# A change to a kernel

A Trainium2 kernel in Tile for eight cores. Each change is traced through the code before it is run; then its result is given, and at the end why.

## The inputs

From the reference program:

~~~python
D_MODEL = 1024
BATCH = 1
SEQ = 512
DEPTH = 2
N_MIXERS = 2
N_GLA_LAYERS = (DEPTH + 1) // 2
N_ATTN_LAYERS = DEPTH // 2
GRID_W = 64
GLA_HEADS = 4
GLA_KEY_DIM = D_MODEL // 2
GLA_VAL_DIM = D_MODEL
GLA_DK = GLA_KEY_DIM // GLA_HEADS
GLA_DV = GLA_VAL_DIM // GLA_HEADS
GLA_GATE_RANK = 16
GLA_GATE_NORMALIZER = 16.0
GLA_CHUNK = 64
GLA_IN_DIM = 2 * GLA_KEY_DIM + 2 * GLA_VAL_DIM + 2 * GLA_GATE_RANK
ATTN_HEAD_DIM = 128
ATTN_Q_HEADS = D_MODEL // ATTN_HEAD_DIM
ATTN_KV_HEADS = 2
ATTN_GROUP = ATTN_Q_HEADS // ATTN_KV_HEADS
ATTN_QKV_DIM = (ATTN_Q_HEADS + 2 * ATTN_KV_HEADS) * ATTN_HEAD_DIM
QUERY_BLOCK = 128
ROPE_THETA = 10000.0
ROPE_PAIRS_PER_AXIS = ATTN_HEAD_DIM // 4
D_FF = 2816
CONV_WIDTH = 3
NORM_EPS = 1e-6
kernel_name = 'hybrid_gla_gqa2drope_convffn_encoder'
_drawn_inputs = setup_float32
def setup_float32(seed: int = 0) -> dict:
    key = jax.random.key(0)
    ks = jax.random.split(key, 20)
    nrm = lambda k, shape, s: jax.random.normal(k, shape, jnp.float32) * s
    NG, NA = N_GLA_LAYERS, N_ATTN_LAYERS
    return {
        'x': nrm(ks[0], (BATCH, SEQ, D_MODEL), 1.0),
        'norm_mix': 1.0 + nrm(ks[1], (DEPTH, D_MODEL), 0.01),
        'norm_ffn': 1.0 + nrm(ks[2], (DEPTH, D_MODEL), 0.01),
        'gla_w_in': nrm(ks[3], (NG, D_MODEL, GLA_IN_DIM), D_MODEL ** -0.5),
        'gla_w_gate_up_f': nrm(ks[4], (NG, GLA_GATE_RANK, GLA_KEY_DIM), GLA_GATE_RANK ** -0.5),
        'gla_b_gate_f': nrm(ks[5], (NG, GLA_KEY_DIM), 0.1),
        'gla_w_gate_up_b': nrm(ks[6], (NG, GLA_GATE_RANK, GLA_KEY_DIM), GLA_GATE_RANK ** -0.5),
        'gla_b_gate_b': nrm(ks[7], (NG, GLA_KEY_DIM), 0.1),
        'gla_norm': 1.0 + nrm(ks[8], (NG, GLA_DV), 0.01),
        'gla_w_out': nrm(ks[9], (NG, GLA_VAL_DIM, D_MODEL), GLA_VAL_DIM ** -0.5),
        'attn_w_qkv': nrm(ks[10], (NA, D_MODEL, ATTN_QKV_DIM), D_MODEL ** -0.5),
        'attn_q_norm': 1.0 + nrm(ks[11], (NA, ATTN_HEAD_DIM), 0.01),
        'attn_k_norm': 1.0 + nrm(ks[12], (NA, ATTN_HEAD_DIM), 0.01),
        'attn_w_out': nrm(ks[13], (NA, ATTN_Q_HEADS * ATTN_HEAD_DIM, D_MODEL),
                          (ATTN_Q_HEADS * ATTN_HEAD_DIM) ** -0.5),
        'ffn_w_up': nrm(ks[14], (DEPTH, D_MODEL, 2 * D_FF), D_MODEL ** -0.5),
        'ffn_w_conv': nrm(ks[15], (DEPTH, CONV_WIDTH, 2 * D_FF), CONV_WIDTH ** -0.5),
        'ffn_b_conv': nrm(ks[16], (DEPTH, 2 * D_FF), 0.01),
        'ffn_w_down': nrm(ks[17], (DEPTH, D_FF, D_MODEL), D_FF ** -0.5),
    }
def setup_float32(seed=0):
    import zlib
    import numpy as np
    out = dict(_drawn_inputs(seed))
    spreads = {}
    factors = {'norm_mix': 4.313,
     'norm_ffn': 5.795,
     'gla_b_gate_f': 2.853,
     'gla_b_gate_b': 2.903,
     'gla_norm': 8.0,
     'attn_q_norm': 38.552,
     'attn_k_norm': 45.035,
     'ffn_b_conv': 16.48}
    for name, (base, spread) in spreads.items():
        noise = np.random.default_rng([zlib.crc32(name.encode()), seed]).standard_normal(out[name].shape)
        drawn = base * np.exp(spread * noise) if base else spread * noise
        out[name] = __import__('jax').numpy.asarray(drawn.astype(out[name].dtype))
    for name, factor in factors.items():
        out[name] = (out[name] * factor).astype(out[name].dtype)
    return out
def setup_inputs():
    return {k: jnp.asarray(v).astype(jnp.bfloat16) for k, v in setup_float32(0).items()}
~~~

## The kernel

This version passes the check below. Parts that the changes do not touch are left out, as marked.

~~~python
import numpy as np
import ml_dtypes
import concourse.bass as bass
from concourse import mybir
F32 = mybir.dt.float32
F16 = mybir.dt.float16
BF = mybir.dt.bfloat16
U8 = mybir.dt.uint8
AF = mybir.ActivationFunctionType
# ... lines 10 to 21 stand in the diff
        "gla_b_gate_f": (None, head),
        "gla_b_gate_b": (None, head),
        "gla_norm": (None, "hbm"),
    }
def _consts():
    p = np.arange(128)
    rot = np.zeros((128, 128), np.float32)
    for d in range(64):
        rot[d + 64, d] = -1.0
# ... lines 31 to 42 left out
def kernel(tc, ins, outs):
    nc = tc.nc
    out = outs[0]
    V, A, G, PE, SP = nc.vector, nc.scalar, nc.gpsimd, nc.tensor, nc.sync
    tri_n, rot_n, cs_n, cm_n = _consts()
    tri_d = nc.inline_tensor(tri_n, name="c_tri")
    rot_d = nc.inline_tensor(rot_n, name="c_rot")
    cs_d = nc.inline_tensor(cs_n, name="c_cs")
    cm_d = nc.inline_tensor(cm_n, name="c_cm")
    pid = SP.partition_id()
    GR = [list(range(8))]
    from contextlib import ExitStack
    with ExitStack() as st:
        cp = st.enter_context(tc.sbuf_pool(name="cp", bufs=1))
        ps = st.enter_context(tc.psum_pool(name="ps", bufs=8))
        POOLQ = {}
        def T(shape, dt, name):
            return cp.tile(shape, dt, name=name)
        def Q(shape, dt, name):
            return POOLQ["q"].tile(shape, dt, name=name)
        def W(shape, dt, tag, bufs=2):
            return POOLQ["q"].tile(shape, dt, name=tag, tag=tag, bufs=bufs)
        def P(shape=(128, 512), dt=F32):
            return ps.tile(list(shape), dt, name="pp", tag="pp")
        gst = ExitStack()
        POOLQ["q"] = gst.enter_context(tc.sbuf_pool(name="gp", bufs=1))
        w_in = ins["gla_w_in"][0].rearrange("(c p) n -> p c n", p=128)
        wr = Q([128, 8, 32], BF, "wr")
        stg = T([32, 128], BF, "stg")
        A.dma_start(out=stg[0:16, :], in_=ins["norm_mix"].rearrange("a (c p) -> (a c) p", p=128))
# ... lines 73 to 79 stand in the diff
        stg2 = T([3, 128], BF, "stg2")
        wup_g = Q([33, 2, 128], BF, "wup_g")
        V.memset(wup_g[:], 0.0)
        rT = T([33, S], F16, "rT")
        V.memset(rT[32:33, :], 1.0)
        wq = Q([128, 8, 128], BF, "wq")
        wk_ = Q([128, 8, 128], BF, "wk_")
        SP.dma_start(out=wq[:], in_=w_in[:, :, bass.ds(hd * 128, 128)])
        SP.dma_start(out=wk_[:], in_=w_in[:, :, bass.ds(hd * 128 + 512, 128)])
        SP.dma_start(out=wup_g[0:16, 0, :], in_=ins["gla_w_gate_up_f"][0])
        SP.dma_start(out=wup_g[16:32, 1, :], in_=ins["gla_w_gate_up_b"][0])
        SP.dma_start(out=wup_g[32:33, 0, :], in_=ins["gla_b_gate_f"][:, :])
        SP.dma_start(out=wup_g[32:33, 1, :], in_=ins["gla_b_gate_b"][:, :])
        SP.dma_start(out=stg2[0:1, :], in_=ins["gla_norm"][:, :])
        identf = T([128, 128], F32, "identf")
        G.memset(identf[:], 1.0)
        G.affine_select(out=identf[:], in_=identf[:], pattern=[[-1, 128]], compare_op=ALU.is_equal, fill=0.0, base=0, channel_multiplier=1)
        cbf = T([128, 128], BF, "cbf")
        G.tensor_copy(cbf[:], identf[:])
        identh = T([128, 128], F16, "identh")
        onesb = T([128, 128], BF, "onesb")
        G.memset(onesb[:], 1.0)
        epsT = T([128, 1], F32, "epsT")
# ... lines 103 to 105 left out
        G.dma_start(out=stg2[1:2, :], in_=ins["attn_q_norm"][:, :])
        G.dma_start(out=stg2[2:3, :], in_=ins["attn_k_norm"][:, :])
        G.dma_start(out=stg[16:32, :], in_=ins["norm_ffn"].rearrange("a (c p) -> (a c) p", p=128))
        G.tensor_copy(identh[:], identf[:])
        lsc = T([128, 1], F32, "lsc")
        G.memset(lsc[:], -0.5 * float(np.log(128.0)))
        def gate(dst, src):
            G.tensor_copy(dst, src)
        wv = Q([128, 8, 128], BF, "wv")
# ... lines 115 to 117 left out
        wo1 = cp.tile([128, 8, D], BF, name="wo1", tag="wo")
        wu, wd, cvt = [None, None], [None, None], [None, None]
        def load_ffn(i, src_gate=None):
            cvt[i] = T([4, 2, 352], BF, f"cvt{i}")
            SP.dma_start(out=cvt[i][0:3], in_=ins["ffn_w_conv"][i].rearrange("k (a n) -> k a n", a=2)[:, :, bass.ds(pid * 352, 352)])
            SP.dma_start(out=cvt[i][3:4], in_=ins["ffn_b_conv"][i:i + 1].rearrange("k (a n) -> k a n", a=2)[:, :, bass.ds(pid * 352, 352)])
            wu[i] = T([128, 8, 2, 352], BF, f"wu{i}")
            if src_gate is not None:
                gate(wu[i][0:1, 0, 1, 0:1], src_gate)
            src = ins["ffn_w_up"][i].rearrange("(c p) n -> p c n", p=128)
            for q in range(2):
                for a in (1, 0):
                    SP.dma_start(out=wu[i][:, 4 * q:4 * q + 4, a, :], in_=src[:, 4 * q:4 * q + 4, bass.ds(pid * 352 + a * 2816, 352)])
        def load_wd(i, src_gate=None):
            wd[i] = T([128, 3, D], BF, f"wd{i}")
            if src_gate is not None:
                gate(wd[i][0:1, 0, 0:1], src_gate)
            for q in range(2):
                SP.dma_start(out=wd[i][:, q, :], in_=ins["ffn_w_down"][i, 128 * q:128 * q + 128, :])
            SP.dma_start(out=wd[i][0:96, 2, :], in_=ins["ffn_w_down"][i, 256:352, :])
        kvh = pid // 4
# ... lines 139 to 150 stand in the diff
        cv = [T([128, 6, 4], F32, f"cv{i}") for i in range(2)]
        for i in range(2):
# ... lines 153 to 159 stand in the diff
            inc = cc.remote_dma_broadcast_einops(dst, src, remote_sem=s, **{kind: pat})
            cc.wait_inc(s, inc, acquire=[dst])
        def a2a(dst, src):
            bcast(dst, src, "rearrange", "R p S f -> S p R f")
# ... lines 164 to 170 stand in the diff
            p = P()
            for k in range(n):
                PE.matmul(p[:], lhsT=onesb[:], rhs=zz[:] if src is None else src, start=(k == 0), stop=(k == n - 1))
        f2 = lambda t: t[:].rearrange("p a b -> p (a b)")
        warm(7)
        ssa = Q([64, 4], F32, "ssa")
        j1 = Q([64, 512], BF, "ja")
        j2 = Q([64, 512], BF, "jb")
        A.activation(j1[:], xo[:, 0:512], AF.Square, accum_out=ssa[:, 0:1])
        V.scalar_tensor_tensor(out=j2[:], in0=xo[:, 512:1024], scalar=1.0, in1=xo[:, 512:1024], op0=ALU.mult, op1=ALU.mult, accum_out=ssa[:, 1:2])
        V.tensor_add(ssa[:, 2:3], ssa[:, 0:1], ssa[:, 1:2])
        A.activation(ssa[:, 3:4], ssa[:, 2:3], AF.Ln, bias=epsT[0:64, :], scale=1.0 / D)
        A.activation(ssa[:, 3:4], ssa[:, 3:4], AF.Exp, scale=-0.5)
# ... lines 184 to 186 left out
        PE.matmul(pv[:, 0:16], lhsT=stg[0:16, :], rhs=cbf[0:16, 0:16], start=True, stop=True)
        V.tensor_copy(vec[:, 0:16], pv[:, 0:16])
        ph = P((128, 8, 64))
        for c in range(8):
            PE.matmul(ph[:, c, :], lhsT=xo[:, c * 128:(c + 1) * 128], rhs=dg[:], start=True, stop=True)
        hs0 = Q([128, 8, 64], F16, "hs0")
        for q in range(NQ):
            V.tensor_tensor(hs0[:, 2 * q:2 * q + 2, :], ph[:, 2 * q:2 * q + 2, :], vec[:, 2 * q:2 * q + 2].unsqueeze(2).to_broadcast([128, 2, 64]), op=ALU.mult)
        prr = P()
        for c in range(8):
            PE.matmul(prr[0:32, 0:64], lhsT=wr[:, c, :], rhs=hs0[:, c, :], start=(c == 0), stop=(c == 7))
        rs = Q([32, 64], F16, "rs")
# ... lines 199 to 209 stand in the diff
        SP.dma_start(out=wg[:], in_=w_in[:, :, bass.ds(pid * 128 + 2048, 128)])
        SP.dma_start(out=cm[:], in_=cm_d[:])
        wosrc = ins["gla_w_out"][0].rearrange("(c p) n -> p c n", p=128)
        for q in range(4):
            SP.dma_start(out=wo1[:, 2 * q:2 * q + 2, :], in_=wosrc[:, 2 * q:2 * q + 2, :])
        load_ffn(0)
        def conv_mm(i):
            p = P()
            for m in range(6):
                a, k = divmod(m, 3)
                w = 128 if k < 2 else 96
                PE.matmul(p[0:w, m * 4:m * 4 + 4], lhsT=cvt[i][:, a, k * 128:k * 128 + w], rhs=cbf[0:4, 0:4], start=True, stop=True)
# ... lines 222 to 228 left out
        pq, pk = P(), P()
# ... lines 230 to 247 left out
        V.scalar_tensor_tensor(out=zas[0][:], in0=zm(0), scalar=-2.0, in1=pzs[0][:], op0=ALU.mult, op1=ALU.add)
# ... lines 249 to 263 left out
        pvn = P((128, 4, 128))
# ... lines 265 to 286 left out
        A.activation(f2(ki[0]), f2(pb[0]), AF.Exp, scale=1.0 / 16)
        A.activation(f2(ki[1]), f2(pb[1]), AF.Exp, scale=1.0 / 16)
        A.activation(f2(ep[0]), f2(pb[0]), AF.Exp, scale=-1.0 / 16)
        A.activation(f2(ep[1]), f2(pb[1]), AF.Exp, scale=-1.0 / 16)
# ... lines 291 to 305 left out
        gg = W([128, 2, 256], F32, "za")
# ... lines 307 to 310 left out
        def ktr(d):
            pt = P((128, 4, 128))
# ... lines 313 to 326 left out
        def state(d, k):
            n = CH[d][k]
            nx = n + 1 if d == 0 else n - 1
# ... lines 330 to 343 left out
        V.tensor_scalar(f2(gs), pg[:], -40.0, None, op0=ALU.max)
        kvs(1)
        state(1, 0)
        state(1, 1)
        state(1, 2)
        A.activation(gs[:], gs[:], AF.Exp, scale=-1.0)
        scores(0)
        A.copy(att[:], pa[0][:])
        A.activation(gs[:], gs[:], AF.Ln, bias=oneT[:])
        scores(1)
# ... lines 354 to 363 stand in the diff
                PE.matmul(po[:, n - ns[0], :], lhsT=Sp[d][:, n, :], rhs=qd[d][:, n, :], start=((d, n) == terms[0]), stop=False)
            pos.append((ns, po))
        for ns, po in pos:
            b = ns[0]
# ... lines 368 to 382 stand in the diff
            r = W(shape, F32, name)
            A.activation(r[:], psum_ap, AF.Ln, bias=epsT[:], scale=1.0 / n)
            A.activation(r[:], r[:], AF.Exp, scale=-0.5)
# ... lines 386 to 609 stand in the diff
        mx = [Q([128, 4], F32, f"mx{i}") for i in range(4)]
        psc = [P() for i in range(4)]
        for i in range(4):
            PE.matmul(psc[i][:], lhsT=qT[:, i * 128:(i + 1) * 128], rhs=kT[:], start=True, stop=True)
        def smax(i):
            V.reduce_max(mx[i][:, 0:1], psc[i][:], axis=mybir.AxisListType.X)
# ... lines 616 to 692 stand in the diff
~~~

## The check

Each version is built for the chip and then run in the instruction-level simulator with its race detector on. The run must end, and the outputs must be finite and agree with the reference within bounds. A version can fail by a data race, a semaphore race, a deadlock, NaN or inf, wrong values, a read of memory that it has not written, or a refusal by the build. The simulator fills memory that was never written with NaN and refuses most reads of bytes that still belong to an earlier tile. Tile gives a tile its slot at its first write; tiles of one tag take their slots in the order in which the code first writes them, while other ready work may be reordered; a deadlock over slots is found when the kernel is built.

## Change 1, to the kernel above

~~~diff
--- before.py
+++ after.py
@@ -10,12 +10,12 @@
 ALU = mybir.AluOpType
 MESH = ("core_a", "core_b", "hbm")
 S, D, NQ = 512, 1024, 4
+HT = 256
 EPS = 1e-6
 ASC = 1.0 / 16.0
 def input_shard_spec():
     head = ("core_a", "core_b")
     return {
-        "x": (None, MESH, None),
         "ffn_w_down": (None, MESH, None),
         "gla_w_gate_up_f": (None, None, head),
         "gla_w_gate_up_b": (None, None, head),
@@ -73,7 +73,8 @@
         A.dma_start(out=wr[:], in_=w_in[:, :, 3072:3104])
         A.preload_act_table_set("natural_log_exp_and_others")
         xo = T([64, D], BF, "xo")
-        SP.dma_start(out=xo[:], in_=ins["x"][0, :, :])
+        for h in range(2):
+            SP.dma_start(out=xo[32 * h:32 * h + 32, :], in_=ins["x"][0, bass.ds(pid * 32 + h * HT, 32), :])
         zz = T([128, 512], BF, "zz")
         V.memset(zz[:], 0.0)
         hd = pid // 2
@@ -139,12 +140,15 @@
         wqkv = T([128, 8, 384], BF, "wqkv")
         wq_src = ins["attn_w_qkv"][0].rearrange("(c p) n -> p c n", p=128)
         rotm = T([128, 128], F16, "rotm")
-        ro = T([128, 8, 64], BF, "ro")
-        rog = T([128, 8, 64], F32, "rog")
-        hall = [[T([128, 2, 8, 64], F16, f"hall{i}{q}") for q in range(NQ)] for i in range(4)]
-        rec = [[T([128, 8, 2, 64], F16, f"rec{i}{q}") for q in range(NQ)] for i in range(2)]
-        rat = T([128, 8, 64], BF, "rat")
-        oall = [T([64, 8, 256], BF, f"oall{q}") for q in range(NQ)]
+        ro = [T([128, 8, 32], BF, f"ro{h}") for h in range(2)]
+        rog = [T([128, 8, 32], F32, f"rog{h}") for h in range(2)]
+        h3 = [T([128, 2, S], F16, f"h3{q}") for q in range(NQ)]
+        hall = [[T([128, 4, S], F16, f"hall{i}{q}") for q in range(2)] for i in range(3)]
+        NR = [2, 4]
+        rec = [[[T([128, 8, 8 // NR[h], 32], F16, f"rec{i}{h}{q}") for q in range(NR[h])] for h in range(2)] for i in range(2)]
+        rat = [T([128, 8, 32], BF, f"rat{h}") for h in range(2)]
+        oall_t = T([128, 8, 512], BF, "oall")
+        oall = [[oall_t[64 * h + 32 * q:64 * h + 32 * q + 32] for q in range(2)] for h in range(2)]
         vec = T([128, 40], F32, "vec")
         nm = lambda i: vec[:, 8 * i:8 * i + 8]
         nf = lambda i: vec[:, 16 + 8 * i:24 + 8 * i]
@@ -153,7 +157,7 @@
             G.memset(cv[i][:], 0.0)
         cc = st.enter_context(tc.collective(
             replica_groups=GR, sems=44,
-            shared_outs=[rT[0:32, :], ro[:], rog[:], rat[:]] + [t[:] for t in oall] + [t[:] for h in hall + rec for t in h]))
+            shared_outs=[rT[0:32, :]] + oall[0] + oall[1] + [t[:] for l in [ro, rog, h3, rat] + hall + rec[0] + rec[1] for t in l]))
         sems = list(cc.sems)
         def bcast(dst, src, kind, pat):
             s = sems.pop(0)
@@ -164,7 +168,7 @@
         def gather(dst, src):
             bcast(dst, src, "repeat", "R p f -> S p R f")
         def gather_h(dst, src):
-            bcast(dst, src, "repeat", "R p c t -> S p c R t")
+            bcast(dst.rearrange("p c (r t) -> p c r t", t=32), src, "repeat", "R p c t -> S p c R t")
         ENG = mybir.EngineType
         st.enter_context(tc.manual_schedule(engines={ENG.PE, ENG.Pool, ENG.SP}))
         def warm(n, src=None):
@@ -199,11 +203,11 @@
         V.tensor_copy(rs[:], prr[0:32, 0:64])
         for q in range(NQ):
             if q == NQ - 1:
-                gather(rT[0:32, :].rearrange("p (r t) -> p r t", t=64), rs[:])
-            gather_h(hall[3][q][:], hs0[:, 2 * q:2 * q + 2, :])
+                bcast(rT[0:32, :].rearrange("p (h r t) -> p h r t", h=2, t=32), rs[:].rearrange("p (h t) -> p h t", h=2), "repeat", "R p h t -> S p h R t")
+            bcast(h3[q][:].rearrange("p c (h r t) -> p c h r t", h=2, t=32), hs0[:, 2 * q:2 * q + 2, :].rearrange("p c (h t) -> p c h t", h=2), "repeat", "R p c h t -> S p c h R t")
         warm(2, f2(hs0))
-        h0 = [hall[3][c // 2][:, c % 2].rearrange("p r t -> p (r t)") for c in range(8)]
-        g3 = hall[3][NQ - 2][0:1, 0, 0, 0:1]
+        h0 = [h3[c // 2][:, c % 2, :] for c in range(8)]
+        g3 = h3[NQ - 2][0:1, 0, 0:1]
         gate(wv[0:1, 0, 0:1], g3)
         SP.dma_start(out=wv[:], in_=w_in[:, :, bass.ds(pid * 128 + 1024, 128)])
         SP.dma_start(out=tri[:], in_=tri_d[:])
@@ -354,10 +358,10 @@
         V.copy_predicated(att[:], cm[:].unsqueeze(1).to_broadcast([128, 4, 128]), pa[1][:])
         A.activation(gs[:], gs[:], AF.Exp, scale=-1.0)
         V.scalar_tensor_tensor(out=f2(gg), in0=pg[:], scalar=vec[:, 32:33], in1=f2(gs), op0=ALU.mult, op1=ALU.mult)
-        so = Q([128, 8, 64], BF, "so")
-        sog = Q([128, 8, 64], F32, "sog")
+        so = Q([128, 2, 8, 32], BF, "so")
+        sog = Q([128, 2, 8, 32], F32, "sog")
         pos = []
-        for ns in ((2, 3), (0, 1)):
+        for ns in ((0, 1), (2, 3)):
             po = P((128, 2, 128))
             terms = [(0, n) for n in ns if n > 0] + [(1, n) for n in reversed(ns) if n < 3]
             for d, n in terms:
@@ -368,15 +372,16 @@
             for n in ns:
                 PE.matmul(po[:, n - b, :], lhsT=vn[:, n, :], rhs=att[:, n, :], start=False, stop=(n == ns[1]))
             sl = slice(b * 128, b * 128 + 256)
-            A.activation(f2(so)[:, sl], f2(po), AF.Square)
-            V.tensor_mul(f2(sog)[:, sl], f2(po), f2(gg)[:, sl])
-        a2a(ro[:], so[:])
-        a2a(rog[:], sog[:])
+            h = b // 2
+            A.activation(so[:, h].rearrange("p s t -> p (s t)"), f2(po), AF.Square)
+            V.tensor_mul(sog[:, h].rearrange("p s t -> p (s t)"), f2(po), f2(gg)[:, sl])
+            a2a(ro[h][:], so[:, h])
+            a2a(rog[h][:], sog[:, h])
         cvp = conv_mm(0)
         conv_evac(0, cvp)
         gla.close()
-        load_wd(0, rog[0:1, 0, 0:1])
-        warm(4, f2(so))
+        load_wd(0, rog[1][0:1, 0, 0:1])
+        warm(4)
         gst.close()
         POOLQ["q"] = st.enter_context(tc.sbuf_pool(name="lp", bufs=1, reuse_waits="tile"))
         def rstd_from(psum_ap, n, shape, name):
@@ -386,224 +391,316 @@
             return r
         def resid(xo_):
             ps_ = []
-            for q in range(NQ):
-                p = P((128, 2, 64))
+            for q in range(2):
+                p = P((128, 4, 32))
                 PE.matmul(f2(p), lhsT=identf[:], rhs=f2(xo_[q]), start=True, stop=False)
                 ps_.append(p)
             return ps_
         def out_proj(wo, on, ps_, name, norm):
             xs = []
-            for q in range(NQ):
+            for q in range(2):
                 p = ps_[q]
-                for j in range(2):
-                    jj = q * 2 + j
+                for j in range(4):
+                    jj = q * 4 + j
                     for r in range(8):
-                        PE.matmul(p[:, j, :], lhsT=wo[:, r, jj * 128:(jj + 1) * 128], rhs=on[:, r, :], start=False, stop=(j == 1 and r == 7))
-                sq = W([128, 2, 64], BF, f"sq{q}")
+                        PE.matmul(p[:, j, :], lhsT=wo[:, r, jj * 128:(jj + 1) * 128], rhs=on[:, r, :], start=False, stop=(j == 3 and r == 7))
+                sq = W([128, 4, 32], BF, f"sq{q}")
                 A.activation(sq[:], p[:], AF.Square)
-                x = T([128, 2, 64], F32, f"{name}{q}")
+                x = T([128, 4, 32], F32, f"{name}{q}")
                 V.tensor_copy(x[:], p[:])
                 xs.append(x)
                 norm.feed(x, sq)
             return xs
         class Norm:
-            def __init__(self, wv_, dst, fill=None):
-                self.wv, self.dst = wv_, dst
-                self.fill = fill or (lambda: warm(6))
+            def __init__(self, wv_, dst, h):
+                self.wv, self.dst, self.h = wv_, dst, h
                 self.p = P()
-                self.sq, self.xw, self.xs = [], [], []
+                self.sq, self.xw = [], []
             def feed(self, x, sq=None):
                 q = len(self.sq)
                 if sq is None:
-                    sq = W([128, 2, 64], BF, f"sq{q}")
+                    sq = W([128, 4, 32], BF, f"sq{q}")
                     A.activation(sq[:], x[:], AF.Square)
-                xw = W([128, 2, 64], F32, f"xw{q}")
-                G.tensor_tensor(xw[:], x[:], self.wv[:, 2 * q:2 * q + 2].unsqueeze(2).to_broadcast([128, 2, 64]), op=ALU.mult)
-                self.xs.append(x)
+                xw = W([128, 4, 32], F32, f"xw{q}")
+                G.tensor_tensor(xw[:], x[:], self.wv[:, 4 * q:4 * q + 4].unsqueeze(2).to_broadcast([128, 4, 32]), op=ALU.mult)
                 self.sq.append(sq)
                 self.xw.append(xw)
-                if q > 1:
-                    self.mm(q - 2)
-            def mm(self, q):
-                for c in range(2):
-                    PE.matmul(self.p[:, 0:64], lhsT=onesb[:], rhs=self.sq[q][:, c, :], start=(q == 0 and c == 0), stop=(q == NQ - 1 and c == 1))
-            def finish(self):
-                self.mm(NQ - 2)
-                self.mm(NQ - 1)
-                self.fill()
-                r = rstd_from(self.p[:, 0:64], D, [128, 64], "rn")
-                hs = W([128, 8, 64], F16, "hs")
-                for q in range(NQ):
-                    V.scalar_tensor_tensor(out=hs[:, 2 * q:2 * q + 2, :], in0=self.xw[q][:], scalar=1.0, in1=r[:].unsqueeze(1).to_broadcast([128, 2, 64]), op0=ALU.mult, op1=ALU.mult)
-                    for z in range(2):
-                        gather_h(self.dst[q][:, :, :, 32 * z:32 * z + 32], hs[:, 2 * q:2 * q + 2, 32 * z:32 * z + 32])
-                warm(2, f2(hs))
-        sqv = ro[:].rearrange("p (h two) t -> p h two t", two=2)
-        p = P((128, 4, 64))
-        for k in range(2):
-            PE.matmul(p[:], lhsT=onesb[:], rhs=sqv[:, :, k, :], start=(k == 0), stop=(k == 1))
-        res = []
-        for q in range(NQ):
-            px = P((128, 2, 64))
-            for j in range(2):
-                PE.matmul(px[:, j, :], lhsT=xo[:, (2 * q + j) * 128:(2 * q + j + 1) * 128], rhs=cbf[0:64, 0:64], start=(j == 0), stop=False)
-            res.append(px)
-        warm(2)
-        r = rstd_from(p[:], 256, [128, 4, 64], "rg")
-        on = W([128, 8, 64], F16, "on", bufs=1)
-        onv = on[:].rearrange("p (h two) t -> p h two t", two=2)
-        rgv = rog[:].rearrange("p (h two) t -> p h two t", two=2)
-        for k in range(2):
-            V.tensor_tensor(onv[:, :, k, :], rgv[:, :, k, :], r[:], op=ALU.mult)
-        nrm = Norm(nf(0), hall[0])
-        x1 = out_proj(wo1, on, res, "x1_", nrm)
+            def finish(self, fill=0, newton=False):
+                for q in range(2):
+                    for c in range(4):
+                        PE.matmul(self.p[:, 0:32], lhsT=onesb[:], rhs=self.sq[q][:, c, :], start=(q == 0 and c == 0), stop=(q == 1 and c == 3))
+                if fill:
+                    warm(fill)
+                if newton:
+                    xv = W([128, 32], F32, "nx")
+                    V.tensor_scalar(xv[:], self.p[:, 0:32], 1.0 / D, EPS, op0=ALU.mult, op1=ALU.add)
+                    yi = W([128, 32], mybir.dt.int32, "ny")
+                    V.tensor_scalar(yi[:], xv[:].bitcast(mybir.dt.int32), 1, None, op0=ALU.logical_shift_right)
+                    V.tensor_scalar(yi[:], yi[:], -1, 0x5F3759DF, op0=ALU.mult, op1=ALU.add)
+                    r = yi[:].bitcast(F32)
+                    for k in range(3):
+                        na = W([128, 32], F32, "na")
+                        V.scalar_tensor_tensor(out=na[:], in0=r, scalar=-0.5, in1=r, op0=ALU.mult, op1=ALU.mult)
+                        V.tensor_tensor(na[:], na[:], xv[:], op=ALU.mult)
+                        nb = W([128, 32], F32, "nb")
+                        V.scalar_tensor_tensor(out=nb[:], in0=na[:], scalar=1.5, in1=r, op0=ALU.add, op1=ALU.mult)
+                        r = nb[:]
+                else:
+                    r = rstd_from(self.p[:, 0:32], D, [128, 32], "rn")[:]
+                hs = W([128, 8, 32], F16, "hs")
+                for q in range(2):
+                    V.tensor_tensor(hs[:, 4 * q:4 * q + 4, :], self.xw[q][:], r.unsqueeze(1).to_broadcast([128, 4, 32]), op=ALU.mult)
+                    gather_h(self.dst[q][:, :, self.h * HT:(self.h + 1) * HT], hs[:, 4 * q:4 * q + 4, :])
+        def gla_ssq(h):
+            sqv = ro[h][:].rearrange("p (h two) t -> p h two t", two=2)
+            p = P((128, 4, 32))
+            for k in range(2):
+                PE.matmul(p[:], lhsT=onesb[:], rhs=sqv[:, :, k, :], start=(k == 0), stop=(k == 1))
+            r = rstd_from(p[:], 256, [128, 4, 32], f"rg{h}")
+            on = W([128, 8, 32], F16, f"on{h}", bufs=1)
+            onv = on[:].rearrange("p (h two) t -> p h two t", two=2)
+            rgv = rog[h][:].rearrange("p (h two) t -> p h two t", two=2)
+            for k in range(2):
+                V.tensor_tensor(onv[:, :, k, :], rgv[:, :, k, :], r[:], op=ALU.mult)
+            return on
+        def gla_res(h):
+            res = []
+            for q in range(2):
+                px = P((128, 4, 32))
+                for j in range(4):
+                    PE.matmul(px[:, j, :], lhsT=xo[32 * h:32 * h + 32, (4 * q + j) * 128:(4 * q + j + 1) * 128], rhs=cbf[32 * h:32 * h + 32, 32 * h:32 * h + 32], start=(j == 0), stop=False)
+                res.append(px)
+            return res
+        x1, x2, x3 = [None, None], [None, None], [None, None]
+        resA = gla_res(0)
+        onA = gla_ssq(0)
+        resB = gla_res(1)
+        onB = gla_ssq(1)
+        nrm = Norm(nf(0), hall[0], 0)
+        x1[0] = out_proj(wo1, onA, resA, "x1a", nrm)
         nrm.finish()
         cst = Q([128, 2 * S], F32, "cst")
-        g0 = hall[0][NQ - 1][0:1, 0, 0, 0:1]
-        gate(wqkv[0:1, 0, 128:129], g0)
-        SP.dma_start(out=wqkv[:, :, 128:256], in_=wq_src[:, :, bass.ds(kvh * 128 + 1024, 128)])
-        gate(wqkv[0:1, 0, 0:1], g0)
-        SP.dma_start(out=wqkv[:, :, 0:128], in_=wq_src[:, :, bass.ds(pid * 128, 128)])
-        gate(wqkv[0:1, 0, 256:257], g0)
-        SP.dma_start(out=wqkv[:, :, 256:384], in_=wq_src[:, :, bass.ds(kvh * 128 + 1280, 128)])
-        SP.dma_start(out=rotm[:], in_=rot_d[:])
-        gate(cst[0:1, 0:1], g0)
-        SP.dma_start(out=cst[:], in_=cs_d[:])
         cosT = cst[:, 0:S]
         sinT = cst[:, S:2 * S]
-        wo2 = cp.tile([128, 8, D], BF, name="wo2", tag="wo")
-        wosrc = ins["attn_w_out"][0].rearrange("(c p) n -> p c n", p=128)
-        for q in range(4):
-            gate(wo2[0:1, 2 * q, 0:1], g0)
-            SP.dma_start(out=wo2[:, 2 * q:2 * q + 2, :], in_=wosrc[:, 2 * q:2 * q + 2, :])
-        def ffn(i, hl, xt, name, norm):
+        wo2l = []
+        def gla_b():
+            nrm = Norm(nf(0), hall[0], 1)
+            x1[1] = out_proj(wo1, onB, resB, "x1b", nrm)
+            nrm.finish()
+            wo2 = cp.tile([128, 8, D], BF, name="wo2", tag="wo")
+            wo2l.append(wo2)
+            g0 = hall[0][1][0:1, 0, HT:HT + 1]
+            gate(wqkv[0:1, 0, 128:129], g0)
+            SP.dma_start(out=wqkv[:, :, 128:256], in_=wq_src[:, :, bass.ds(kvh * 128 + 1024, 128)])
+            gate(wqkv[0:1, 0, 0:1], g0)
+            SP.dma_start(out=wqkv[:, :, 0:128], in_=wq_src[:, :, bass.ds(pid * 128, 128)])
+            gate(wqkv[0:1, 0, 256:257], g0)
+            SP.dma_start(out=wqkv[:, :, 256:384], in_=wq_src[:, :, bass.ds(kvh * 128 + 1280, 128)])
+            SP.dma_start(out=rotm[:], in_=rot_d[:])
+            gate(cst[0:1, 0:1], g0)
+            SP.dma_start(out=cst[:], in_=cs_d[:])
+            wosrc = ins["attn_w_out"][0].rearrange("(c p) n -> p c n", p=128)
+            for q in range(4):
+                gate(wo2[0:1, 2 * q, 0:1], g0)
+                SP.dma_start(out=wo2[:, 2 * q:2 * q + 2, :], in_=wosrc[:, 2 * q:2 * q + 2, :])
+        def ffn(i, hl, hook_b, hook_a1, hook_a2):
             c_ = cv[i]
-            tc.keep_in_program_order(A.preload_act_table_set("silu_and_others"))
             acts = [Q([128, S], F16, f"act{i}{k}") for k in range(3)]
             kw = [128, 128, 96]
-            pus = []
-            for k in range(3):
+            def up(p, k, a, lo, hi, o=0):
                 w = kw[k]
-                pu = {1: P(), 0: P()}
-                pus.append(pu)
-                seq = [(q, a, c) for q in range(NQ) for a in (1, 0) for c in range(2)] if k == 0 else [(q, a, c) for a in (1, 0) for q in range(NQ) for c in range(2)]
-                for (q, a, c) in seq:
-                    PE.matmul(pu[a][0:w, :], lhsT=wu[i][:, q * 2 + c, a, k * 128:k * 128 + w], rhs=hl[q][:, c, :, :], start=(q == 0 and c == 0), stop=(q == NQ - 1 and c == 1))
+                for c in range(8):
+                    PE.matmul(p[0:w, o:o + hi - lo], lhsT=wu[i][:, c, a, k * 128:k * 128 + w], rhs=hl[c // 4][:, c % 4, lo:hi], start=(c == 0), stop=(c == 7))
+            def conv(h, k, pu):
+                w = kw[k]
                 us = {}
                 for a in (1, 0):
                     m = a * 3 + k
-                    u = W([128, S], F32, f"u{a}", bufs=2)
-                    A.activation(u[0:w, :], pu[a][0:w, :], AF.Identity, bias=c_[0:w, m, 3:4], scale=c_[0:w, m, 1:2])
-                    V.scalar_tensor_tensor(out=u[0:w, 1:S], in0=pu[a][0:w, 0:S - 1], scalar=c_[0:w, m, 0:1], in1=u[0:w, 1:S], op0=ALU.mult, op1=ALU.add)
-                    V.scalar_tensor_tensor(out=u[0:w, 0:S - 1], in0=pu[a][0:w, 1:S], scalar=c_[0:w, m, 2:3], in1=u[0:w, 0:S - 1], op0=ALU.mult, op1=ALU.add)
+                    u = W([128, HT], F32, f"u{a}", bufs=2)
+                    pa_ = pu[a]
+                    A.activation(u[0:w, :], pa_[0:w, h:h + HT], AF.Identity, bias=c_[0:w, m, 3:4], scale=c_[0:w, m, 1:2])
+                    f, l = 1 - h, HT - h
+                    V.scalar_tensor_tensor(out=u[0:w, f:HT], in0=pa_[0:w, 0:HT - f], scalar=c_[0:w, m, 0:1], in1=u[0:w, f:HT], op0=ALU.mult, op1=ALU.add)
+                    V.scalar_tensor_tensor(out=u[0:w, 0:l], in0=pa_[0:w, 1 + h:1 + h + l], scalar=c_[0:w, m, 2:3], in1=u[0:w, 0:l], op0=ALU.mult, op1=ALU.add)
                     us[a] = u
                     if a == 1:
-                        sg = W([128, S], F32, "sg", bufs=2)
+                        sg = W([128, HT], F32, "sg", bufs=2)
                         A.activation(sg[0:w, :], u[0:w, :], AF.Silu)
-                (G if k < 2 else V).tensor_mul(acts[k][0:w, :], us[0][0:w, :], sg[0:w, :])
-            snd = [W([128, 8, 2, 64], F16, f"snd{q}", bufs=1) for q in range(NQ)]
-            pds = {}
-            def dmm(j, k):
-                if k == 0:
-                    pds[j] = P()
-                PE.matmul(pds[j][:], lhsT=wd[i][0:kw[k], k, j * 128:(j + 1) * 128], rhs=acts[k][0:kw[k], :], start=(k == 0), stop=(k == 2))
-            def evac(j):
-                dst = snd[j // 2][:, :, j % 2, :]
-                srcv = pds[j][:].rearrange("p (s t) -> p s t", t=64)
-                if j % 2 == 0:
-                    A.copy(dst, srcv)
-                else:
-                    V.tensor_copy(dst, srcv)
-                    q = j // 2
-                    a2a(rec[i][q][:].rearrange("p r c t -> p r (c t)"), snd[q][:].rearrange("p r c t -> p r (c t)"))
-            for j in range(7):
-                dmm(j, 0)
-                dmm(j, 1)
+                (G if k < 2 else V).tensor_mul(acts[k][0:w, h * HT:(h + 1) * HT], us[0][0:w, :], sg[0:w, :])
+            def dmm(h, pd, j, k, start, stop):
+                PE.matmul(pd[:, j % 2, :], lhsT=wd[i][0:kw[k], k, j * 128:(j + 1) * 128], rhs=acts[k][0:kw[k], h * HT:(h + 1) * HT], start=start, stop=stop)
+            snd = [[W([128, 8, 8 // NR[h], 32], F16, f"snd{h}{q}", bufs=1) for q in range(NR[h])] for h in range(2)]
+            def evac(h, jp, pd):
+                n = 4 // NR[h]
+                q, o = jp // n, jp % n
+                dst = snd[h][q][:, :, 2 * o:2 * o + 2, :].rearrange("p s c t -> p c s t")
+                srcv = pd[:].rearrange("p c (s t) -> p c s t", t=32)
+                for c in range(2):
+                    if c == 0:
+                        A.copy(dst[:, c], srcv[:, c])
+                    else:
+                        V.tensor_copy(dst[:, c], srcv[:, c])
+                if o == n - 1:
+                    a2a(rec[i][h][q][:].rearrange("p r c t -> p r (c t)"), snd[h][q][:].rearrange("p r c t -> p r (c t)"))
+            puA = [{1: P(), 0: P()}]
+            up(puA[0][1], 0, 1, 0, HT)
+            up(puA[0][0], 0, 0, 0, HT)
+            hook_b()
+            tc.keep_in_program_order(A.preload_act_table_set("silu_and_others"))
+            for a in (1, 0):
+                up(puA[0][a], 0, a, HT, HT + 1, HT)
+            conv(0, 0, puA[0])
+            for k in (1, 2):
+                pu = {1: P(), 0: P()}
+                for a in (1, 0):
+                    up(pu[a], k, a, 0, HT + 1)
+                conv(0, k, pu)
+            pu = {1: P(), 0: P()}
+            for a in (1, 0):
+                up(pu[a], 0, a, HT - 1, S)
+            conv(1, 0, pu)
+            for jp in range(4):
+                pd = P((128, 2, HT))
+                for j in (2 * jp, 2 * jp + 1):
+                    for k in range(3):
+                        dmm(0, pd, j, k, k == 0, k == 2)
+                evac(0, jp, pd)
+            pu = {1: P(), 0: P()}
+            for a in (1, 0):
+                up(pu[a], 1, a, HT - 1, S)
+            conv(1, 1, pu)
+            pu = {1: P(), 0: P()}
+            up(pu[1], 2, 1, HT - 1, S)
+            hook_a1()
+            up(pu[0], 2, 0, HT - 1, S)
+            conv(1, 2, pu)
+            hook_a2()
+            pds = [P((128, 2, HT)) for _ in range(4)]
             for j in range(8):
-                if j >= 7:
-                    dmm(j, 0)
-                    dmm(j, 1)
-                dmm(j, 2)
-                evac(j)
+                for k in range(2):
+                    dmm(1, pds[j // 2], j, k, j % 2 == 0 and k == 0, False)
+            for j in range(8):
+                dmm(1, pds[j // 2], j, 2, False, j % 2 == 1)
+                if j % 2:
+                    evac(1, j // 2, pds[j // 2])
             tc.keep_in_program_order(A.preload_act_table_set("natural_log_exp_and_others"))
-            return snd
-        def ffn_reduce(i, snd, xt, name, norm):
+        def reduce_q(i, h, q):
+            py = P((128, 4, 32))
+            n = NR[h] // 2
+            w = 4 // n
+            for z in range(n):
+                for r in range(8):
+                    PE.matmul(py[:, z * w:(z + 1) * w, :], lhsT=identh[:], rhs=rec[i][h][q * n + z][:, r], start=(r == 0), stop=(r == 7))
+            return py
+        def ffn_reduce(h, xt, name, norm):
             xs = []
-            for q in range(NQ):
-                if q == NQ - 2:
-                    warm(1, snd[3][:].rearrange("p r c t -> p (r c t)")[:, 0:512])
-                py = P((128, 2, 64))
-                for r in range(8):
-                    PE.matmul(py[:], lhsT=identh[:], rhs=rec[i][q][:, r], start=(r == 0), stop=(r == 7))
-                xn = T([128, 2, 64], F32, f"{name}{q}")
+            for q in range(2):
+                py = reduce_q(0, h, q)
+                xn = T([128, 4, 32], F32, f"{name}{q}")
                 V.scalar_tensor_tensor(out=f2(xn), in0=f2(py), scalar=1.0 / ASC, in1=f2(xt[q]), op0=ALU.mult, op1=ALU.add)
                 xs.append(xn)
                 norm.feed(xn)
             return xs
-        snd = ffn(0, hall[0], x1, "x2_", None)
-        nrm = Norm(nm(1), hall[1])
-        x2 = ffn_reduce(0, snd, x1, "x2_", nrm)
-        nrm.finish()
-        load_ffn(1, hall[1][NQ - 1][0:1, 0, 0, 0:1])
-        load_wd(1)
+        nA = []
+        def red_a1():
+            nA.append(Norm(nm(1), hall[1], 0))
+            x2[0] = ffn_reduce(0, x1[0], "x2a", nA[0])
+        def red_a2():
+            nA[0].finish(newton=True)
+        ffn(0, hall[0], gla_b, red_a1, red_a2)
         hl = hall[1]
         attn = ExitStack()
         attn.enter_context(tc.manual_schedule(engines={ENG.DVE, ENG.Activation}))
-        pk, pq = P(), P()
-        pvn = P((128, 4, 128))
-        def proj_q(p, cols, q):
-            for c in (2 * q, 2 * q + 1):
-                PE.matmul(p[:], lhsT=wqkv[:, c, cols:cols + 128], rhs=hl[q][:, c % 2, :, :], start=(c == 0), stop=(c == 7))
-        def vmm(i):
+        kT = Q([128, S], F16, "kT")
+        qT = Q([128, S], F16, "qT")
+        va = Q([128, 4, 128], BF, "va")
+        rq = W([128, 4], F32, "rq", bufs=1)
+        nrq = W([128, 4], F32, "nrq", bufs=1)
+        def proj(cols, h):
+            p = P()
             for c in range(8):
-                PE.matmul(pvn[:, i, :], lhsT=hl[c // 2][:, c % 2].rearrange("p r t -> p (r t)")[:, i * 128:(i + 1) * 128], rhs=wqkv[:, c, 256:384], start=(c == 0), stop=(c == 7))
-        for (p_, cols, q) in ((pk, 128, 0), (pq, 0, 0), (pk, 128, 1), (pk, 128, 2), (pk, 128, 3), (pq, 0, 1), (pq, 0, 2)):
-            proj_q(p_, cols, q)
-        sqk = W([128, S], BF, "sqk", bufs=1)
-        A.activation(sqk[:], pk[:], AF.Square)
-        kw_ = W([128, S], F16, "kw", bufs=1)
-        A.activation(kw_[:], pk[:], AF.Copy, scale=vec[:, 34:35])
-        pss = P()
-        PE.matmul(pss[:], lhsT=onesb[:], rhs=sqk[:], start=True, stop=True)
-        prk = P()
-        PE.matmul(prk[:], lhsT=rotm[:], rhs=kw_[:], start=True, stop=True)
-        proj_q(pq, 0, 3)
-        t1k = W([128, S], F32, "u1", bufs=2)
-        G.tensor_tensor(t1k[:], kw_[:], cosT, op=ALU.mult)
-        t2k = W([128, S], F32, "u0", bufs=2)
-        V.tensor_tensor(t2k[:], prk[:], sinT, op=ALU.mult)
-        V.tensor_add(t1k[:], t1k[:], t2k[:])
-        rk = W([128, S], F32, "sg")
-        A.activation(rk[:], pss[:], AF.Ln, bias=epsT[:], scale=1.0 / 128)
-        qw = W([128, S], F16, "qw", bufs=1)
-        A.activation(qw[:], pq[:], AF.Copy, scale=vec[:, 33:34])
-        A.activation(rk[:], rk[:], AF.Exp, scale=-0.5)
-        vmm(0)
-        vmm(1)
-        prq = P()
-        PE.matmul(prq[:], lhsT=rotm[:], rhs=qw[:], start=True, stop=True)
-        t1q = W([128, S], F32, "u1", bufs=2)
-        G.tensor_tensor(t1q[:], qw[:], cosT, op=ALU.mult)
-        t2q = W([128, S], F32, "u0", bufs=2)
-        V.tensor_tensor(t2q[:], prq[:], sinT, op=ALU.mult)
-        kT = Q([128, S], F16, "kT")
-        V.tensor_tensor(kT[:], t1k[:], rk[:], op=ALU.mult)
-        qT = Q([128, S], F16, "qT")
-        V.tensor_add(qT[:], t1q[:], t2q[:])
-        sqq = W([128, S], BF, "sqq", bufs=1)
-        A.activation(sqq[:], pq[:], AF.Square)
-        vmm(2)
-        vmm(3)
-        psq = P()
-        for i in range(4):
-            PE.matmul(psq[:, i:i + 1], lhsT=sqq[:, i * 128:(i + 1) * 128], rhs=onesb[:, 0:1], start=True, stop=True)
-        rq = W([128, 4], F32, "rq", bufs=1)
-        A.activation(rq[:], psq[:, 0:4], AF.Ln, bias=epsT[:], scale=1.0 / 128)
-        A.activation(rq[:], rq[:], AF.Exp, scale=-0.5, bias=lsc[:])
-        nrq = W([128, 4], F32, "nrq", bufs=1)
-        G.tensor_scalar(nrq[:], rq[:], -1.0, None, op0=ALU.mult)
-        va = Q([128, 4, 128], BF, "va")
-        A.copy(va[:], pvn[:])
+                PE.matmul(p[:, 0:HT], lhsT=wqkv[:, c, cols:cols + 128], rhs=hl[c // 4][:, c % 4, h * HT:(h + 1) * HT], start=(c == 0), stop=(c == 7))
+            return p
+        def vproj(h):
+            p = P((128, 2, 128))
+            for i in range(2):
+                t0 = h * HT + i * 128
+                for c in range(8):
+                    PE.matmul(p[:, i, :], lhsT=hl[c // 4][:, c % 4, t0:t0 + 128], rhs=wqkv[:, c, 256:384], start=(c == 0), stop=(c == 7))
+            return p
+        class Prep:
+            def __init__(self, h):
+                self.h, self.sl = h, slice(h * HT, (h + 1) * HT)
+            def k1(self, pk):
+                h = self.h
+                self.sqk = W([128, HT], BF, f"sqk{h}", bufs=1)
+                self.kw = W([128, HT], F16, f"kw{h}", bufs=1)
+                A.activation(self.kw[:], pk[:, 0:HT], AF.Copy, scale=vec[:, 34:35])
+                A.activation(self.sqk[:], pk[:, 0:HT], AF.Square)
+            def k2(self):
+                self.prk = P()
+                PE.matmul(self.prk[:, 0:HT], lhsT=rotm[:], rhs=self.kw[:], start=True, stop=True)
+                self.pss = P()
+                PE.matmul(self.pss[:, 0:HT], lhsT=onesb[:], rhs=self.sqk[:], start=True, stop=True)
+                self.t1k = W([128, HT], F32, "u1", bufs=2)
+                G.tensor_tensor(self.t1k[:], self.kw[:], cosT[:, self.sl], op=ALU.mult)
+            def k3(self):
+                t2k = W([128, HT], F32, "u0", bufs=2)
+                V.tensor_tensor(t2k[:], self.prk[:, 0:HT], sinT[:, self.sl], op=ALU.mult)
+                rk = W([128, HT], F32, "sg")
+                A.activation(rk[:], self.pss[:, 0:HT], AF.Ln, bias=epsT[:], scale=1.0 / 128)
+                A.activation(rk[:], rk[:], AF.Exp, scale=-0.5)
+                V.tensor_add(self.t1k[:], self.t1k[:], t2k[:])
+                V.tensor_tensor(kT[:, self.sl], self.t1k[:], rk[:], op=ALU.mult)
+            def q1(self, pq):
+                h = self.h
+                self.qw = W([128, HT], F16, f"qw{h}", bufs=1)
+                A.activation(self.qw[:], pq[:, 0:HT], AF.Copy, scale=vec[:, 33:34])
+                self.sqq = W([128, HT], BF, f"sqq{h}", bufs=1)
+                A.activation(self.sqq[:], pq[:, 0:HT], AF.Square)
+            def q2(self):
+                self.prq = P()
+                PE.matmul(self.prq[:, 0:HT], lhsT=rotm[:], rhs=self.qw[:], start=True, stop=True)
+                self.psq = P()
+                for i in range(2):
+                    PE.matmul(self.psq[:, i:i + 1], lhsT=self.sqq[:, i * 128:(i + 1) * 128], rhs=onesb[:, 0:1], start=True, stop=True)
+                self.t1q = W([128, HT], F32, "u1", bufs=2)
+                G.tensor_tensor(self.t1q[:], self.qw[:], cosT[:, self.sl], op=ALU.mult)
+            def q3(self):
+                h = self.h
+                t2q = W([128, HT], F32, "u0", bufs=2)
+                V.tensor_tensor(t2q[:], self.prq[:, 0:HT], sinT[:, self.sl], op=ALU.mult)
+                V.tensor_add(qT[:, self.sl], self.t1q[:], t2q[:])
+                A.activation(rq[:, 2 * h:2 * h + 2], self.psq[:, 0:2], AF.Ln, bias=epsT[:], scale=1.0 / 128)
+                A.activation(rq[:, 2 * h:2 * h + 2], rq[:, 2 * h:2 * h + 2], AF.Exp, scale=-0.5, bias=lsc[:])
+                G.tensor_scalar(nrq[:, 2 * h:2 * h + 2], rq[:, 2 * h:2 * h + 2], -1.0, None, op0=ALU.mult)
+        a_, b_ = Prep(0), Prep(1)
+        pk = proj(128, 0)
+        a_.k1(pk)
+        pq = proj(0, 0)
+        a_.q1(pq)
+        nrm = Norm(nm(1), hall[1], 1)
+        x2[1] = ffn_reduce(1, x1[1], "x2b", nrm)
+        a_.k2()
+        nrm.finish()
+        a_.k3()
+        load_ffn(1, hall[1][1][0:1, 0, HT:HT + 1])
+        load_wd(1)
+        a_.q2()
+        a_.q3()
+        pv_ = vproj(0)
+        A.copy(va[:, 0:2, :], pv_[:])
+        warm(4)
+        pk = proj(128, 1)
+        b_.k1(pk)
+        pq = proj(0, 1)
+        b_.q1(pq)
+        b_.k2()
+        b_.k3()
+        b_.q2()
+        pv_ = vproj(1)
+        b_.q3()
+        A.copy(va[:, 2:4, :], pv_[:])
         pr_ = [Q([128, S], BF, f"pr{i}") for i in range(4)]
         dga = [Q([128, 128], BF, f"dga{i}") for i in range(4)]
         pT = [Q([128, 4, 128], BF, f"pT{i}") for i in range(4)]
@@ -616,77 +713,84 @@
         def sexp(i):
             V.tensor_mul(mx[i][:, 1:2], mx[i][:, 0:1], nrq[:, i:i + 1])
             A.activation(pr_[i][:], psc[i][:], AF.Exp, bias=mx[i][:, 1:2], scale=rq[:, i:i + 1], accum_out=mx[i][:, 2:3])
-        def srec(i):
+        def sdiag(i):
             V.reciprocal(mx[i][:, 3:4], mx[i][:, 2:3])
-        def sdiag(i):
             V.tensor_scalar(dga[i][:], cbf[:], mx[i][:, 3:4], None, op0=ALU.mult)
         def ptr(i):
             p = P((128, 4, 128))
             for kb in range(4):
                 PE.matmul(p[:, kb, :], lhsT=pr_[i][:, kb * 128:(kb + 1) * 128], rhs=dga[i][:], start=True, stop=True)
             return p
-        def pv_mm(i):
+        def pv_mm(po, i):
             for kb in range(4):
-                PE.matmul(po[i // 2][:, (i % 2) * 128:(i % 2 + 1) * 128], lhsT=va[:, kb, :], rhs=pT[i][:, kb, :], start=(kb == 0), stop=(kb == 3))
-        warm(8)
+                PE.matmul(po[:, (i % 2) * 128:(i % 2 + 1) * 128], lhsT=va[:, kb, :], rhs=pT[i][:, kb, :], start=(kb == 0), stop=(kb == 3))
+        oat = [Q([128, 8, 32], BF, f"oat{h}") for h in range(2)]
+        warm(6)
         smax(0)
+        sexp(0)
         smax(1)
-        sexp(0)
+        sexp(1)
         smax(2)
-        sexp(1)
+        sdiag(0)
+        sexp(2)
+        p0 = ptr(0)
+        sdiag(1)
         smax(3)
-        sexp(2)
+        p1 = ptr(1)
+        A.copy(pT[0][:], p0[:])
         sexp(3)
-        srec(0)
-        srec(1)
-        sdiag(0)
-        sdiag(1)
-        p0 = ptr(0)
-        p1 = ptr(1)
-        V.tensor_copy(pT[0][:], p0[:])
-        A.copy(pT[1][:], p1[:])
-        srec(2)
-        srec(3)
+        V.tensor_copy(pT[1][:], p1[:])
+        poA = P()
+        pv_mm(poA, 0)
+        pv_mm(poA, 1)
         sdiag(2)
+        p2 = ptr(2)
+        V.tensor_copy(f2(oat[0]), poA[:, 0:256])
+        a2a(rat[0][:], oat[0][:])
         sdiag(3)
-        p2 = ptr(2)
-        po = [P(), P()]
-        pv_mm(0)
         p3 = ptr(3)
-        pv_mm(1)
-        V.tensor_copy(pT[2][:], p2[:])
-        A.copy(pT[3][:], p3[:])
-        oat = Q([128, 8, 64], BF, "oat")
-        V.tensor_copy(f2(oat)[:, 0:256], po[0][:, 0:256])
-        pv_mm(2)
-        pv_mm(3)
-        A.copy(f2(oat)[:, 256:512], po[1][:, 0:256])
+        A.copy(pT[2][:], p2[:])
+        V.tensor_copy(pT[3][:], p3[:])
+        resA = resid(x2[0])
+        poB = P()
+        pv_mm(poB, 2)
+        pv_mm(poB, 3)
+        A.copy(f2(oat[1]), poB[:, 0:256])
+        a2a(rat[1][:], oat[1][:])
         attn.close()
-        a2a(rat[:], oat[:])
-        res = resid(x2)
-        warm(2, f2(oat))
         conv_evac(1, conv_mm(1))
-        nrm = Norm(nf(1), hall[2])
-        x3 = out_proj(wo2, rat, res, "x3_", nrm)
+        nrm = Norm(nf(1), hall[2], 0)
+        x3[0] = out_proj(wo2l[0], rat[0], resA, "x3a", nrm)
         nrm.finish()
-        snd = ffn(1, hall[2], x3, "x4_", None)
-        outv = out[0].rearrange("(r p) d -> p r d", p=64)
-        def out_tr(q):
+        warm(3)
+        def attn_b():
+            resB = resid(x2[1])
+            nrm = Norm(nf(1), hall[2], 1)
+            x3[1] = out_proj(wo2l[0], rat[1], resB, "x3b", nrm)
+            nrm.finish()
+        outv = out[0].rearrange("(h r p) d -> h p r d", h=2, p=32)
+        def out_q(h, q):
+            py = reduce_q(1, h, q)
+            t = Q([128, 4, 32], BF, f"x4b{h}{q}")
+            V.scalar_tensor_tensor(out=f2(t), in0=f2(py), scalar=1.0 / ASC, in1=f2(x3[h][q]), op0=ALU.mult, op1=ALU.add)
+            return t
+        def out_tr(h, q, t):
             pt = P((128, 512), BF)
-            for c in range(2):
-                PE.transpose(pt[0:64, c * 128:(c + 1) * 128], x4b[q][:, c, :], cbf[:])
-            os_ = Q([64, 256], BF, f"os{q}")
-            V.tensor_copy(os_[:], pt[0:64, 0:256])
-            gather(oall[q][:], os_[:])
-            SP.dma_start(out=outv[:, :, q * 256:(q + 1) * 256], in_=oall[q][:])
-        x4b = []
-        for q in range(NQ):
-            py = P((128, 2, 64))
-            for r in range(8):
-                PE.matmul(py[:], lhsT=identh[:], rhs=rec[1][q][:, r], start=(r == 0), stop=(r == 7))
-            t = Q([128, 2, 64], BF, f"x4b{q}")
-            V.scalar_tensor_tensor(out=f2(t), in0=f2(py), scalar=1.0 / ASC, in1=f2(x3[q]), op0=ALU.mult, op1=ALU.add)
-            x4b.append(t)
-            if q > 0:
-                out_tr(q - 1)
-        out_tr(NQ - 1)
+            for c in range(4):
+                PE.transpose(pt[0:32, c * 128:(c + 1) * 128], t[:, c, :], cbf[:])
+            os_ = os_t[64 * h + 32 * q:64 * h + 32 * q + 32, :]
+            V.tensor_copy(os_, pt[0:32, :])
+            gather(oall[h][q], os_)
+            SP.dma_start(out=outv[h][:, :, q * 512:(q + 1) * 512], in_=oall[h][q])
+        x4 = []
+        os_t = Q([128, 512], BF, "os")
+        def out_a1():
+            x4.extend([out_q(0, 0), out_q(0, 1)])
+        def out_a2():
+            out_tr(0, 0, x4[0])
+            out_tr(0, 1, x4[1])
+        ffn(1, hall[2], attn_b, out_a1, out_a2)
+        t0 = out_q(1, 0)
+        t1 = out_q(1, 1)
+        out_tr(1, 0, t0)
+        out_tr(1, 1, t1)
~~~

### Trace

1. The hunks in order.
- `HT = 256`; `"x"` leaves the shard spec.
- `xo` is loaded by two SP DMAs of 32 rows each.
- `ro`, `rog`, `rat`, `rec` split per half; `h3` replaces `hall[3]`; `hall[0..2]` become two [128,4,512] tiles each; one `oall_t` is viewed as four 32-partition slices.
- `shared_outs` is flattened anew; `gather_h` rearranges its dst.
- `rT` and `h3` are sent with a half dimension.
- The GLA tail goes in half order, with four a2a calls.
- `resid`, `out_proj`, `Norm` use two groups of four chunks and 32 tokens; a Newton rsqrt is added.
- `ffn` runs in halves with hooks; `reduce_q` is new.
- Attention preparation, softmax order and output are per half.

2. Tokens. Core `pid` loads rows `pid * 32 + h * HT`, 32 of them, into partitions 32h..32h+31. Core 7, h=1: 224+256=480..511, inside 512 once `x` is unsharded. The outgoing view `"p (h r t) -> p h r t"` with h=2, t=32 gives r=8, so core r lands at h*256+r*32, the same row. The output view `"(h r p) d -> h p r d"` has p=32, r=8: again h*256+r*32+p. All three agree.

3. Semaphores. `sems=44`, one popped per broadcast. rT 1, h3 4, ro/rog 4: 9. GLA norms 2+2: 13. FFN 0 sends NR 2+4: 19. Attention norms 4: 23. rat 2: 25. Last norms 4: 29. FFN 1: 35. Out 4: 39. The old code used exactly 44, so none runs short, and each broadcast keeps its own.

4. Does every remote target have one writer phase? `hall[i][q]` receives columns h*256..h*256+255 once per half; `rec[i][h][q]`, `ro[h]`, `rog[h]`, `rat[h]` and each `oall[h][q]` are targets once. A core running ahead can therefore not overwrite data still being read. The flattened list covers them all: `rec[0]` and `rec[1]` are lists over h of lists of tiles, so `for t in l` reaches tiles.

5. GLA tail. For ns=(0,1), terms are (0,1),(1,1),(1,0); the first has start=True and clears the bank's bits, and the rest find clear or set bits correctly. For (2,3): (0,2),(0,3),(1,2). b=0 gives h=0, b=2 gives h=1; `so[:, h]` takes 256 columns as 8 destinations of 32. The three printed calls `state(1, 0..2)` precede this; the forward calls are left out, but PE issue of the po loop still follows the same text.

6. `gla_res(1)`: lhsT `xo[32:64]`, rhs `cbf[32:64, 32:64]`, K=32 starting at 32, a legal row tile. The diagonal block of the identity is an identity, so px holds x transposed. j=0 starts, j=1..3 write under clear bits. The PSUM page warns about different row tiles in one bank at the same time: is a full-height `out_proj` matmul such a case? It follows into the same px, but `onB`, a chain of PE, ACT and DVE work issued after resB, must exist before `out_proj` for B can start, and all four px writes precede the ssq matmul in PE order, where the TensorE page says matmuls complete in program order. That separates them.

7. FFN, first half. `up(puA[0][1], 0, 1, 0, HT)` fills columns 0..255. After `hook_b`, `up(..., HT, HT + 1, HT)` starts again in the same bank. Does the second start destroy the first? The PSUM page says only bits are cleared and unwritten data stays; nothing accumulates onto 0..255 later. Column 256 is overwritten then summed over c=1..7.

8. `conv` edges. h=0: f=1, l=256; left reads pa 0..254 into u 1..255, right reads pa 1..256 into u 0..255. h=1: pa index 0 is token 255; centre 1..256; left pa 0..255 into u 0..255; right pa 2..256 into u 0..254. Token 511 has no right neighbour, token 0 no left. Right in both halves, and every column read was written.

9. Down projection. Half 0: each j is a complete group before the next start in its bank. Half 1: start only at even j, k=0; odd j's k=0 finds its columns' bits clear and overwrites; k=1, 2 add. `evac`, h=0: n=2, jp=3 gives q=1, o=1, chunks 6 and 7. h=1: n=1, q=jp. `reduce_q`: h=0 uses one rec of four chunks; h=1 uses recs 2q and 2q+1 at columns z*2. Indices match. ACT and DVE both read the pd bank; Tile serializes same-bank pairs of engines.

10. PSUM slots, eight. In ffn: puA 2, resB 2 and the norm's one make 5. At the tail: four pds, plus conv(1,2)'s pair and nA's bank, 7, all with readers that need nothing later. `Norm.p` gets its slot only at `finish`, so the early `P()` holds none. Attention: four psc, a warm bank, then p0, p1, poA as psc tiles are released by sexp; no wait runs backwards.

11. Engine order. Pool's gates in `gla_b` wait for `hall[0][1]` half B, which depends on Pool's earlier `xw` products; conv's Pool products come after. The first write of `wo2` follows both `out_proj(wo1, ...)` calls, so the single `wo` slot can be handed over. In the attention block, `load_ffn(1, ...)` gates on half B after `nrm.finish()`, before `a_.q2`'s Pool product; half B does not need that. ACT and DVE there list `sexp(i)` after `smax(i)` and `sdiag(i)` after `sexp(i)`; PE `ptr(i)` after both. No cycle.

12. Newton. `xv` = mean + EPS from one PSUM input. The shift on int32 bits is a separate instruction, in raw-bit mode. The second computes magic minus yi in fp32: near 1.6e9 the spacing is 128 at most, a relative error near 1e-5 in the seed. Three steps of (1.5 − 0.5·x·r²)·r from a few percent reach fp32 accuracy. Each trip's `nb` outlives its reader in two buffers. How the builder encodes an integer immediate of a shift the Trainium skill states only as a raw 32-bit pattern; that remains a small doubt.

13. Output. `pt[0:32]` is copied by DVE to `os_t` at 0, 32, 64 or 96; PSUM to SBUF, one input, quadrant starts. Source and destination slices share partitions. Four output DMAs cover disjoint halves and column halves.

14. Space. h3 8192 + hall 24576 = 32768, the old total; rec 16384 as before; oall falls from 16384 to 8192; u and sg tiles halve. Shrinking overall.

15. Weighing. No certain fault appears. The riskiest new access is the second start in puA's bank before conv reads columns 0..255, closed by the rule that a start clears bits and not data; the integer-immediate Newton seed comes next. The forecast is that the version passes, the remaining doubt lying in builder checks and the unseen lines.

Verdict before the run: it passes the check (chance of passing: 79 in 100).

### Result

The version passed the check.

## Why change 1 passed

A near version read memory that it had not written, or went out of bounds:

~~~text
concourse.bass_interp.WorkerFailure: Worker process crashed during simulation: 1 (exit code 1), 2 (exit code 1), 3 (exit code 1), 4 (exit code 1), 5 (exit code 1), 6 (exit code 1), 7 (exit code 1), 8 (exit code 1)
Worker 1 raised RuntimeError: Attempt to read data for sbuf tensor hall01_163 (id: 38) accessed memory that's uninitialized
(The other workers' errors are in this exception's `raised`, and on stderr.)
~~~

From that version to this one (the hunks that bear on the fault; 2 others are left out):

~~~diff
--- before.py
+++ after.py
@@ -480,26 +480,28 @@
         x1[0] = out_proj(wo1, onA, resA, "x1a", nrm)
         nrm.finish()
+        cst = Q([128, 2 * S], F32, "cst")
+        cosT = cst[:, 0:S]
+        sinT = cst[:, S:2 * S]
+        wo2l = []
         def gla_b():
             nrm = Norm(nf(0), hall[0], 1)
             x1[1] = out_proj(wo1, onB, resB, "x1b", nrm)
             nrm.finish()
-        cst = Q([128, 2 * S], F32, "cst")
-        g0 = hall[0][1][0:1, 0, HT:HT + 1]
-        gate(wqkv[0:1, 0, 128:129], g0)
-        SP.dma_start(out=wqkv[:, :, 128:256], in_=wq_src[:, :, bass.ds(kvh * 128 + 1024, 128)])
-        gate(wqkv[0:1, 0, 0:1], g0)
-        SP.dma_start(out=wqkv[:, :, 0:128], in_=wq_src[:, :, bass.ds(pid * 128, 128)])
-        gate(wqkv[0:1, 0, 256:257], g0)
-        SP.dma_start(out=wqkv[:, :, 256:384], in_=wq_src[:, :, bass.ds(kvh * 128 + 1280, 128)])
-        SP.dma_start(out=rotm[:], in_=rot_d[:])
-        gate(cst[0:1, 0:1], g0)
-        SP.dma_start(out=cst[:], in_=cs_d[:])
-        cosT = cst[:, 0:S]
-        sinT = cst[:, S:2 * S]
-        wo2 = cp.tile([128, 8, D], BF, name="wo2", tag="wo")
-        wosrc = ins["attn_w_out"][0].rearrange("(c p) n -> p c n", p=128)
-        for q in range(4):
-            gate(wo2[0:1, 2 * q, 0:1], g0)
-            SP.dma_start(out=wo2[:, 2 * q:2 * q + 2, :], in_=wosrc[:, 2 * q:2 * q + 2, :])
+            wo2 = cp.tile([128, 8, D], BF, name="wo2", tag="wo")
+            wo2l.append(wo2)
+            g0 = hall[0][1][0:1, 0, HT:HT + 1]
+            gate(wqkv[0:1, 0, 128:129], g0)
+            SP.dma_start(out=wqkv[:, :, 128:256], in_=wq_src[:, :, bass.ds(kvh * 128 + 1024, 128)])
+            gate(wqkv[0:1, 0, 0:1], g0)
+            SP.dma_start(out=wqkv[:, :, 0:128], in_=wq_src[:, :, bass.ds(pid * 128, 128)])
+            gate(wqkv[0:1, 0, 256:257], g0)
+            SP.dma_start(out=wqkv[:, :, 256:384], in_=wq_src[:, :, bass.ds(kvh * 128 + 1280, 128)])
+            SP.dma_start(out=rotm[:], in_=rot_d[:])
+            gate(cst[0:1, 0:1], g0)
+            SP.dma_start(out=cst[:], in_=cs_d[:])
+            wosrc = ins["attn_w_out"][0].rearrange("(c p) n -> p c n", p=128)
+            for q in range(4):
+                gate(wo2[0:1, 2 * q, 0:1], g0)
+                SP.dma_start(out=wo2[:, 2 * q:2 * q + 2, :], in_=wosrc[:, 2 * q:2 * q + 2, :])
         def ffn(i, hl, hook_b, hook_a1, hook_a2):
             c_ = cv[i]
~~~

The place that broke in the near version is the load gate `g0 = hall[0][1][0:1, 0, HT:HT + 1]`. Column `HT` is token 256, the first column of the second half. It is filled only by the `gather_h` calls in the second half's `nrm.finish()`, inside `gla_b`, which runs when `ffn` reaches `hook_b()`.

In the near version the `def` ended at `nrm.finish()`, while `g0` and its `gate(...)` calls stood after it at the outer level. They were therefore traced before `gla_b` was called. The settled rule for `cc.wait_inc` is that, of this core's reads and writes of the acquired buffer, only the later ones wait for the count. A read traced earlier has no writer to wait for, and the earlier first-half `nrm.finish()` acquires only columns 0 to 255. The message names `hall01`, which is `f"hall{i}{q}"` with i=0, q=1, as uninitialized. It does not name the instruction; likely it is the first gate, on `wqkv[0:1, 0, 128:129]`.

The passing version puts `g0` and every gate after `nrm.finish()` inside `gla_b`, so the read follows `cc.wait_inc(s, inc, acquire=[dst])`. The same move puts the first write of `wo2` after the last `out_proj(wo1, ...)`. What that half of the move alone prevents was not run.

On a chip. No chip run of this version is shown, and a pass in the simulator leaves that open.

The trace in hindsight. The forecast was right. Step 11 came nearest: it places the gates in `gla_b`, says they wait for `hall[0][1]` half B, and sets the first write of `wo2` after both uses of `wo1`. It treats the gate as a possible cycle and never asks whether the gather is traced before the read, which was the real hazard; step 15 ranks other places as riskiest. The recount agrees: 39 semaphores popped now against 44 before, 32768 bytes for `h3` and `hall`, 257 columns per second-half bank. The pass settles step 12's doubt on the integer immediate for the build and simulator only. Step 5 leaned partly on forward `state` calls that are left out.

To carry over. When a block that fills a buffer is moved into a function called later, check that every read of what the block fills, gates for weight loads included, is traced after the block and not merely printed below the definition.
